# A change to a kernel

A Trainium2 kernel in raw Bass. Each change is traced through the code before it is run; then its result is given, and at the end why.

## The inputs

From the reference program:

~~~python
D_MODEL = 1024
BATCH = 1
SEQ = 1024
DEPTH = 1
HEAD_A = 64
N_HEADS_A = 8
C_A = N_HEADS_A * HEAD_A
R_DECAY = 64
R_ICLR = 64
R_VRES = 32
GN_EPS = HEAD_A * 1e-5
C_B = 512
CONV_W = 3
C_C = 512
POOL_WINDOWS = (2, 4, 8, 16)
N_POOL_GROUPS = 4
G_C = C_C // N_POOL_GROUPS
N_BRANCH = 3
BRANCH_W = 512
NORM_EPS = 1e-6
N_RWKV_IN = 4 * C_A + R_DECAY + R_ICLR
N_CONV_IN = 4 * C_B
N_POOL_IN = 2 * C_C
N_GATE_IN = N_BRANCH * D_MODEL
N_IN = N_RWKV_IN + N_CONV_IN + N_POOL_IN + N_GATE_IN
N_META = 16
CHUNK = 64
META_PAD = (-N_META) % CHUNK
N_FGROUPS = 4
FGROUP_DIM = 128
F_WIDTH = N_FGROUPS * FGROUP_DIM
N_HEADS = 8
HEAD_DK = 128
HEAD_DV = 128
QK_WIDTH = N_HEADS * HEAD_DK
V_WIDTH = N_HEADS * HEAD_DV
QKV_WIDTH = 2 * QK_WIDTH + V_WIDTH
CONV_K = 5
SPLIT_SIZES = (F_WIDTH, QKV_WIDTH, V_WIDTH, 4 * N_HEADS, D_MODEL, D_MODEL)
IN_WIDTH = sum(SPLIT_SIZES)
N_GROUPS = 8
EXPERTS_PER_GROUP = 8
N_EXPERTS = N_GROUPS * EXPERTS_PER_GROUP
TOP_K = 2
D_EXPERT = 256
def setup_inputs(seed=0):
    out = dict(first_inputs(seed))
    for name, value in second_inputs(seed + 1).items():
        if name != "x":
            out[name + "_2"] = value
    return out
def setup_inputs(seed=0):
    import zlib
    import numpy as np
    out = dict(_drawn_inputs(seed))
    spreads = {}
    factors = {'rwkv_w_up': 8.0,
     'rwkv_a0': 3.107,
     'rwkv_gn_b': 4.422,
     'a_log_bwd_2': 2.744,
     'out_norm_g_2': 3.628,
     'b_router_group_2': 17.89,
     'b_router_expert_2': 23.167}
    for name, (base, spread) in spreads.items():
        noise = np.random.default_rng([zlib.crc32(name.encode()), seed]).standard_normal(out[name].shape)
        drawn = base * np.exp(spread * noise) if base else spread * noise
        out[name] = jnp.asarray(drawn.astype(out[name].dtype))
    for name, factor in factors.items():
        out[name] = (out[name] * factor).astype(out[name].dtype)
    return out
~~~

## The kernel

This version passes the check below. Parts that the changes do not touch are left out, as marked.

~~~python
from contextlib import ExitStack, nullcontext
import numpy as np
import concourse.bass as bass
from concourse import mybir
F32 = mybir.dt.float32
I32 = mybir.dt.int32
F32R = mybir.dt.float32r
ALU = mybir.AluOpType
ACT = mybir.ActivationFunctionType
AX = mybir.AxisListType
ds = bass.ds
P = 128
# ... lines 13 to 15 left out
SEQ = 1024
N_META = 16
LEN = SEQ + N_META
C_BR = 512
CT = C_BR // P
# ... lines 21 to 28 left out
RCH = SEQ // RC
# ... lines 30 to 52 left out
N_PRE = 12
# ... lines 54 to 70 left out
    def __init__(self, eng, sem, base=0):
        self.eng, self.sem, self.base, self.n = eng, sem, base, 0
# ... lines 73 to 78 left out
        self.sem, self.keys, self.n = sem, keys, len(keys)
# ... lines 80 to 94 left out
class Beside:
# ... lines 96 to 98 left out
    def upto(self, place):
        while self.place is not None and self.place <= place:
            self.place = next(self.program, None)
END = 1 << 20
class Stage:
    def __init__(self, nc, ctx, name):
        self.nc, self.ctx, self.name, self.taken = nc, ctx, name, []
        ctx.callback(self.give_back)
    def give_back(self):
        self.nc.clear_and_free_semaphores(self.taken)
        self.nc.all_engine_barrier()
    def sb(self, name, shape, dt=F32):
        return self.ctx.enter_context(self.nc.sbuf_tensor(f"{self.name}_{name}_sb", shape, dt))
    def ps(self, name, shape, dt=F32):
        return self.ctx.enter_context(self.nc.psum_tensor(f"{self.name}_{name}_ps", shape, dt))
    def sem(self, name):
        self.taken.append(self.nc.alloc_semaphore(name=f"{self.name}_{name}"))
        return self.taken[-1]
    def sems(self, name, n=2):
        return [self.sem(f"{name}{k}") for k in range(n)]
class Projection:
    def __init__(self, nc, ctx, name, kept, n_tok, w, dst):
        st = Stage(nc, ctx, name)
# ... lines 122 to 133 left out
        self.stored = st.sems("stored")
# ... lines 135 to 147 left out
class Stretch:
# ... lines 149 to 153 left out
        self.mm_done, self.evac, self.stored = stream.mm_done, stream.evac, stream.stored
        self.tiles = [(column + u * P, n * P) for column, n in ranges for u in range(n)]
        self.per = len(self.tiles)
# ... lines 157 to 171 left out
    def load(self, sp, i, u, width=P, column=None):
        s = self.place(u)
        sp.wait_ge(self.w_split, self.number(i, u) + 1)
        at = self.column_of(i, u, width) if column is None else slice(column, column + width)
# ... lines 176 to 256 left out
def norm_project(nc, name, src, n_tok, rows, gain, stream, stretches, ident_d, rms_d, beside=None):
    n_tiles = n_tok // rows
    h_hi, h_lo = stream.h_hi, stream.h_lo
    with ExitStack() as ctx:
        st = Stage(nc, ctx, name)
# ... lines 262 to 283 left out
        for tiles, _, _ in stretches:
            tiles.psum = lambda s, n: bank[:, 4 * s + n, :]
        extra = beside(st, ident, bank, x_in, xn_rdy, n_tiles) if beside else None
        def each_tile(eng, step, peel=False):
# ... lines 288 to 295 left out
            for tiles, width, after in stretches:
                opened = peel and tiles is first and tiles.turns > 1
# ... lines 298 to 308 left out
        whole = [-(-(a + m) // rows) for a, m in (first.pcs[n] for n in early)]
# ... lines 310 to 395 left out
        def _(pe):
# ... lines 397 to 423 left out
            def multiply(tiles, i, u, width, after, at):
                begun = len(early) if tiles is first and isinstance(i, int) and i == u == 0 else 0
                tiles.product(pe, i, u, width, between=(lambda n: more.upto((at, n))) if more else None, begun=begun)
            each_tile(pe, multiply, peel=True)
def conv_branch(nc, pT, conv_w, ybT, tiles):
    with ExitStack() as ctx:
        st = Stage(nc, ctx, "conv")
        tiles.bank_in(st)
        assert tiles.per == CT
        W = conv_w.shape[1]
        pad = W - 1
        inp = st.sb("bcuz", [P, 2, 4, SEQ])
        taps = st.sb("taps", [P, CT, W])
        cu = st.sb("cu", [P, pad + SEQ])
        y = st.sb("y", [P, 2, SEQ])
        sz = st.sb("silu_z", [P, 2, SEQ])
        o = st.sb("o", [P, 2, SEQ])
# ... lines 441 to 445 left out
        stored = st.sems("stored")
# ... lines 447 to 449 left out
        def _(sp):
            sp.dma_start(taps[:, :, :], conv_w.rearrange("(j p) w -> p j w", p=P)).then_inc(tp, 16)
            for j in range(CT):
                if j == 2:
                    tiles.load(sp, 0, CT - 1)
# ... lines 455 to 459 left out
            tiles.load(sp, 0, CT)
# ... lines 461 to 465 left out
        def _(act):
            def gate(j):
# ... lines 468 to 470 left out
                act.activation(sz[:, j % 2, :], inp[:, j % 2, 3, :], ACT.Silu).then_inc(silu, 1)
            def put(j):
                act.wait_ge(out_rdy, j + 1)
                act.dma_start(ybT[j * P:(j + 1) * P, :], o[:, j % 2, :]).then_inc(stored[j % 2], 16)
            gate(0)
            for j in range(CT):
                if j < CT - 1:
# ... lines 478 to 480 left out
            tiles.store(act, 0, CT - 1)
            for q in stored:
                act.wait_ge(q, 16 * (CT // 2))
        @block.vector
        def _(dve):
# ... lines 486 to 489 left out
            for j in range(CT):
# ... lines 491 to 493 left out
                c.then(dve.tensor_tensor(cu[:, pad:pad + SEQ], inp[:, s, 1, :], inp[:, s, 2, :], ALU.mult))
                c.then(dve.tensor_scalar(y[:, 0, :], cu[:, 0:SEQ], taps[:, j, 0:1], None, ALU.mult))
                for k in range(1, W):
                    c.then(dve.scalar_tensor_tensor(y[:, k % 2, :], cu[:, k:k + SEQ], taps[:, j, k:k + 1],
# ... lines 498 to 503 left out
                dve.tensor_tensor(o[:, s, :], y[:, W % 2, :], sz[:, s, :], ALU.mult).then_inc(out_rdy, 1)
                if j + 2 < CT:
                    tiles.split(dve, 0, j + 2)
            tiles.split(dve, 0, CT)
def pool_branch(nc, pT, pool_w, pool_scale, inv_cnt_d, ycT, tiles, opening):
    with ExitStack() as ctx:
        st = Stage(nc, ctx, "pool")
        tiles.bank_in(st)
        G = len(POOL_WINDOWS)
        pad = max(POOL_WINDOWS)
        u = st.sb("u", [P, G, pad + SEQ])
        z = st.sb("z", [P, G, SEQ])
# ... lines 516 to 518 left out
        sums = st.sb("sums", [P, 2, pad + SEQ])
        edge = st.sb("edge", [P, pad])
        pooled = st.sb("pooled", [P, G, SEQ])
        sz = st.sb("silu_z", [P, G, SEQ])
        o = st.sb("o", [P, G, SEQ])
# ... lines 524 to 533 left out
        stored = st.sem("stored")
        block = ctx.enter_context(nc.Block())
        @block.sync
        def _(sp):
# ... lines 538 to 550 left out
            for g in range(G):
                sp.wait_ge(out_rdy, g + 1)
                sp.dma_start(ycT[g * P:(g + 1) * P, :], o[:, g, :]).then_inc(stored, 16)
            sp.wait_ge(stored, 16 * G)
        @block.scalar
        def _(act):
            for g in range(G):
                act.wait_ge(z_ld[g], 16)
                act.activation(sz[:, g, :], z[:, g, :], ACT.Silu).then_inc(silu, 1)
# ... lines 560 to 562 left out
        def _(dve):
# ... lines 564 to 566 left out
            def finish(g):
                dve.wait_ge(silu, g + 1)
                dve.wait_ge(mixed, g + 1)
                for h in range(2):
                    last = dve.scalar_tensor_tensor(o[:, g, h * 512:(h + 1) * 512], ps[:, g % 2, h, :], scale[:, g:g + 1],
                                                    sz[:, g, h * 512:(h + 1) * 512], ALU.mult, ALU.mult)
                last.then_inc(out_rdy, 1)
            for g, win in enumerate(POOL_WINDOWS):
                dve.wait_ge(u_ld[g], 16)
                src, k, n = u[:, g, :], 1, 0
                while k < win:
                    c.then(dve.tensor_tensor(sums[:, n, pad:], src[:, pad:], src[:, pad - k:pad + SEQ - k], ALU.add))
# ... lines 579 to 607 left out
def rwkv_prepare(nc, pT, prm, blockones_d, chunk_mask_d, ar_d, bk_d, v_d, wc_d, bonus_d, sz_d, tiles):
    columns, mu_lora, w_up, a_up = prm
    with ExitStack() as ctx:
        st = Stage(nc, ctx, "prep")
        tiles.bank_in(st)
        N = SEQ
# ... lines 614 to 638 left out
        sz = sh[:, 3, :]
# ... lines 640 to 659 left out
        stored = st.sem("stored")
# ... lines 661 to 664 left out
        def _(sp):
# ... lines 666 to 670 left out
            with sp.Fori(0, CT) as j:
# ... lines 672 to 685 left out
                sp.dma_start(bonus_d[ds(j * P, P), :], bon[:, :]).then_inc(stored, 16)
                sp.dma_start(sz_d[ds(j * P, P), :], sz).then_inc(stored, 16)
            sp.wait_ge(stored, 96 * (CT + 1))
        @block.scalar
        def _(act):
# ... lines 691 to 693 left out
            with act.Fori(0, CT) as j:
# ... lines 695 to 704 left out
                act.activation(sz, sz, ACT.Silu).then_inc(z_rdy, 1)
# ... lines 706 to 716 left out
        def _(pe):
            with pe.Fori(0, CT) as j:
# ... lines 719 to 741 left out
        def _(dve):
# ... lines 743 to 751 left out
            with dve.Fori(0, CT) as j:
# ... lines 753 to 798 left out
class ScanOpening:
    SLOTS = 4
    def __init__(self, nc, ctx, ar_d, bk_d, v_d):
        st = Stage(nc, ctx, "scan_opening")
        self.ar = st.sb("ar", [P, self.SLOTS, CT, 2, RC])
        self.bk = st.sb("bk", [P, self.SLOTS, CT, 2, RC])
        self.v = st.sb("v", [P, self.SLOTS, CT, RC])
# ... lines 806 to 815 left out
def rwkv_scan(nc, opening, wc_d, masks_d, yT_d, tiles):
    NP = CT
# ... lines 818 to 821 left out
    with ExitStack() as ctx:
        st = Stage(nc, ctx, "scan")
        masks = st.sb("masks", [P, 4, RC])
        assert SLOTS == opening.SLOTS and NP == CT
        ar, bk, vb = opening.ar, opening.bk, opening.v
        wc = st.sb("wc", [P, NP, RCH])
        S = st.sb("S", [P, 2, NP, RC])
# ... lines 829 to 842 left out
        tiles.psum = lambda s, n: bank[:, TILE_B + n, :]
# ... lines 844 to 848 left out
        stored = st.sems("y_stored")
# ... lines 850 to 852 left out
        order = [("gb",), ("nT",), ("tok",), ("v",), ("gk",), ("NT", 1), ("gv",)]
# ... lines 854 to 900 left out
        def _(t):
# ... lines 902 to 912 left out
            def together(*some):
                lasts = [None] * len(some)
                going = list(enumerate(some))
                while going:
                    for k, one in list(going):
                        last = next(one, None)
                        if last is None:
# ... lines 920 to 1115 left out
                    dr.step(v.tensor_tensor(S[:, 1 - s, :, :], S[:, 1 - s, :, :], wc[:, :, c:c + 1].broadcast_to([P, NP, RC]), ALU.mult), "S")
# ... lines 1117 to 1146 left out
        def _(a):
# ... lines 1148 to 1150 left out
            y_v = yT_d.rearrange("(p c) (n t) -> c n p t", c=P, t=RC)
# ... lines 1152 to 1168 left out
                    ac.step(a.activation(gv[:, s, :, :], region(B_B, 0, NP, RC), ACT.Copy), x)
                elif x == "NT":
                    r, = w
                    pe.wait(a, c, *key)
                    if r < ROUNDS:
                        to, of = nn[:, r % 2, pairs[0], :, :].rearrange("p a x t -> p (a x t)"), bank[:, A_B, 0:2 * HERE * RC]
                    else:
                        to, of = nn[:, r % 2, pairs[0], 1, :], region(A_B, 0, HERE, RC)
                    ac.step(a.activation(to, of, ACT.Copy), *key)
                else:
                    px.wait(a, c, *key)
                    ac.step(a.activation(pp[:, s, pairs[1], :], region(B_B + 1, 0, HERE, RC), ACT.Copy), *key)
            def put(c):
                s = c % 2
                dr.wait(a, c, "Y")
                a.dma_start(y_v[:, c:c + 1, :, :].rearrange("c n p t -> c (n p) t"), yo[:, s, :, :]).then_inc(stored[s], 16)
            for key in ac_keys:
                prepare(0, key)
            for c in range(RCH):
                more = iter(ac_keys if c + 1 < RCH else ())
                def upto(*key):
                    for k in more:
                        prepare(c + 1, k)
                        if k == key:
                            return
                pr.wait(a, c, "U")
                ar_.step(a.activation(U[:, :, :], region(R_B, 0, NP, RC), ACT.Copy), "U")
                upto("gv")
                pr.wait(a, c, "Y")
                if c >= 2:
                    a.wait_ge(stored[c % 2], 16 * (c // 2))
                ar_.step(a.activation(yo[:, c % 2, :, :], region(R_B, 0, NP, RC), ACT.Copy), "Y")
                upto("NT", 2)
                put(c)
                upto("P", 1)
                if c < tiles.per:
                    tiles.store_first(a, 0, c, first_done, first_free)
                upto("P", ROUNDS)
                if c < tiles.per:
                    tiles.store_second(a, 0, c, first_free)
            for q in stored:
                a.wait_ge(q, 16 * (RCH // 2))
        @block.gpsimd
        def _(g):
            go.begin(g)
            g.wait_ge(cst, 32)
            for c in range(RCH):
                for r in rounds:
                    dv.wait(g, c, "NT", r)
                    if r > 2:
                        px.wait(g, c, "P", r - 2)
                    elif r == 1 and c:
# ... lines 1221 to 1227 stand in the diff
        assert tiles.per == 2 and CT == 4
        N = SEQ
        blk = st.sb("blockmean", [P, P])
        y = st.sb("y", [P, CT, N])
        bon = st.sb("bonus", [P, CT, N])
        sz = st.sb("silu_z", [P, CT, N])
        par = st.sb("par", [P, 2, CT])
        eps = st.sb("eps", [P, 1])
        sq = st.sb("sq", [P, 2, N])
        rn = st.sb("rn", [P, 2, N])
        mean = st.ps("mean", [P, 2, 2, 512])
        var = mean
        cst = st.sem("consts_loaded")
        blk_ld = st.sem("blockmean_loaded")
        y_ld = st.sems("y_loaded", CT)
        bz_ld = st.sems("bonus_and_z_loaded", CT)
        mean_rdy = st.sem("mean_ready")
        d_rdy = st.sem("deviation_ready")
        sq_rdy = st.sem("square_ready")
        var_rdy = st.sem("var_ready")
        ln_rdy = st.sem("ln_ready")
# ... lines 1249 to 1255 stand in the diff
        @block.sync
        def _(sp):
            sp.dma_start(y[:, 0, :], yT_d[rows(0), :]).then_inc(y_ld[0], 16)
            sp.dma_start(y[:, 1, :], yT_d[rows(1), :]).then_inc(y_ld[1], 16)
            sp.dma_start(blk[:, :], blockmean_d).then_inc(blk_ld, 16)
            tiles.load(sp, 0, 1)
            for j in range(2, CT):
                sp.dma_start(y[:, j, :], yT_d[rows(j), :]).then_inc(y_ld[j], 16)
            sp.dma_start(eps[:, :], gn_eps_d).then_inc(cst, 16)
            sp.dma_start(par[:, 0, :], gn_w).then_inc(cst, 16)
            sp.dma_start(par[:, 1, :], gn_b).then_inc(cst, 16)
            for j in range(CT):
                for dst, src in ((bon, bonus_d), (sz, sz_d)):
                    sp.dma_start(dst[:, j, :], src[rows(j), :]).then_inc(bz_ld[j], 16)
        @block.tensor
        def _(pe):
            def means(j):
                pe.wait_ge(y_ld[j], 16)
                if j >= 2:
                    pe.wait_ge(ln_rdy, j - 1)
                for h in half:
                    last = pe.matmul(mean[:, j % 2, h.start // 512, :], blk[:, :], y[:, j, h], start=True, stop=True)
                last.then_inc(mean_rdy, 1)
            def variances(j):
                pe.wait_ge(sq_rdy, j + 1)
                for h in half:
                    last = pe.matmul(var[:, j % 2, h.start // 512, :], blk[:, :], sq[:, j % 2, h], start=True, stop=True)
                last.then_inc(var_rdy, 1)
            def first_means(n):
                pe.wait_ge(blk_ld, 16)
                means(0)
                means(1)
            def last_variances(n):
                variances(2)
                variances(3)
            tiles.product(pe, 0, 0, between=first_means)
            variances(0)
            variances(1)
            means(2)
            means(3)
            tiles.product(pe, 0, 1, between=last_variances)
        @block.scalar
        def _(act):
            def squares(j):
                act.wait_ge(d_rdy, j + 1)
                if j >= 2:
                    act.wait_ge(var_rdy, j - 1)
                act.activation(sq[:, j % 2, :], y[:, j, :], ACT.Square).then_inc(sq_rdy, 1)
            def logs(j):
                act.wait_ge(var_rdy, j + 1)
                if j >= 2:
                    act.wait_ge(step, 2 * (j - 2) + 1)
                for h in half:
                    last = act.activation(rn[:, j % 2, h], var[:, j % 2, h.start // 512, :], ACT.Ln, bias=eps[:, 0:1])
                last.then_inc(ln_rdy, 1)
            def roots(j):
                act.wait_ge(ln_rdy, j + 1)
# ... lines 1313 to 1319 stand in the diff
                if j == 0:
                    tiles.store(act, 0, 0)
                    act.wait_ge(cst, 48)
                for k in (j, j + 1):
                    logs(k)
                for k in (j, j + 1):
                    roots(k)
            put(0)
            put(1)
# ... lines 1329 to 1335 stand in the diff
            def deviations(j):
                dve.wait_ge(mean_rdy, j + 1)
                for h in half:
                    last = dve.tensor_tensor(y[:, j, h], y[:, j, h], mean[:, j % 2, h.start // 512, :], ALU.subtract)
                last.then_inc(d_rdy, 1)
            def outputs(j):
                dve.wait_ge(root, j + 1)
                dve.wait_ge(sq_rdy, j + 1)
                c = Steps(dve, step, 2 * j)
                c.then(dve.scalar_tensor_tensor(y[:, j, :], y[:, j, :], par[:, 0, j:j + 1], rn[:, j % 2, :], ALU.mult, ALU.mult))
                dve.wait_ge(bz_ld[j], 32)
                c.then(dve.scalar_tensor_tensor(y[:, j, :], y[:, j, :], par[:, 1, j:j + 1], bon[:, j, :], ALU.add, ALU.add))
                dve.tensor_tensor(sz[:, j, :], y[:, j, :], sz[:, j, :], ALU.mult).then_inc(out_rdy, 1)
            tiles.split(dve, 0, 1)
            for j in range(2):
                deviations(j)
            for j in range(2, CT):
                deviations(j)
            dve.wait_ge(cst, 48)
# ... lines 1355 to 1361 stand in the diff
    n_tiles = n_tok // rows
    kts = [w.shape[0] // P for w, _ in branches]
    with ExitStack() as ctx:
        st = Stage(nc, ctx, name)
        KY = sum(kts)
        RAW = 5 if router else 6
        if experts:
            y_hi, y_lo, raw = experts.y_hi, experts.y_lo, experts.raw
        else:
            y_hi = st.sb("y_hi", [P, KY, n_tok], F32R)
            y_lo = st.sb("y_lo", [P, KY, n_tok], F32R)
            raw = st.sb("raw", [P, RAW, n_tok])
        wb = st.sb("wb", [P, 2, max(kts), P])
        wb_hi = st.sb("wb_hi", [P, 2, max(kts), P], F32R)
        wb_lo = st.sb("wb_lo", [P, 2, max(kts), P], F32R)
        gate = st.sb("gate", [P, 2, n_tok])
        tmp = st.sb("tmp", [P, n_tok])
        acc = st.sb("acc", [P, n_tok]) if router else None
        mT = st.sb("mT", [P, KT, n_tok])
        neghalf = st.sb("neghalf", [P, 1])
        ssq = st.sb("ssq", [P, 2, 2])
        ms = st.sb("ms", [P, 2])
        rstd = st.sb("rstd", [P, 2])
        flat = lambda z: z[:, :, :].rearrange("p k t -> p (k t)")
        wo_hi = flat(y_hi)[:, 0:KT * D].rearrange("p (k d) -> p k d", k=KT)
        wo_lo = flat(y_lo)[:, 0:KT * D].rearrange("p (k d) -> p k d", k=KT)
        if max(kts) == KT:
            stg_hi, stg_lo = wb_hi[:, :, :, 0:rows], wb_lo[:, :, :, 0:rows]
        else:
            stg_hi = st.sb("stg_hi", [P, 2, KT, rows], F32R)
            stg_lo = st.sb("stg_lo", [P, 2, KT, rows], F32R)
        res = st.sb("res", [P, 2, D])
        wo_raw = [raw[:, k, 0:D] for k in range(RAW)] + [res[:, s, :] for s in range(2)] + ([acc[:, 0:D]] if router else [])
        assert len(wo_raw) == KT
        wo_place = [min(n for n in range(NB) if sum(kts[:n + 1]) * n_tok >= (k + 1) * D) for k in range(KT)]
        early = [k for k in range(KT) if wo_place[k] < NB - 1]
        assert all(wo_place[k] <= k // 4 for k in early)
        gain = st.sb("gain", [P, D]) if post_gain is not None else None
        if router:
            assert post_gain is None and max(kts) == KT and n_tok >= D
            r_gain_d, w_rg, b_rg, w_re, b_re, ident_d, rms_d, hn_d, chosen, low_ids, low_ids_d = router
            ident = st.sb("ident", [P, P])
            rms_cols = st.sb("rms_cols", [P, 2])
            wr = st.sb("w_router", [P, KT, N_LOG])
            bias = st.sb("bias", [P, N_LOG])
            lg = st.sb("tile_logits", [P, 2, N_LOG + N_CHO])
            masked = st.sb("tile_masked", [P, N_EXP])
            ranked = st.sb("tile_ranked", [P, N_EXP])
            taken = st.sb("tile_taken", [P, N_EXP])
            g_rank = st.sb("tile_group_ranked", [P, N_GRP])
            g_off = st.sb("tile_group_off", [P, N_GRP])
            picked = st.sb("tile_picked", [P, 3])
            route_step = st.sem("route_step")
# ... lines 1415 to 1417 left out
            hnT = wb[:, :, :, 0:rows]
# ... lines 1419 to 1441 left out
        parts = [(n, k) for n in range(NB) for k in range(kts[n])]
        upto = [sum(kts[:n + 1]) for n in range(NB)]
# ... lines 1444 to 1486 left out
        stored = st.sems("out_stored")
        copied = st.sem("copied")
        block = ctx.enter_context(nc.Block())
        k0 = [sum(kts[:n]) for n in range(NB)]
        n_units = KT * NB
# ... lines 1492 to 1494 left out
        beside_branch = [[k for k in early if n and k // 4 == n - 1] for n in range(NB)]
        def units(eng, step, first=True, opened=None, behind_first=None, spare=None):
            last = KT // 2 - 1
            for n in range(NB):
                ends = n == NB - 1
# ... lines 1500 to 1521 left out
        def _(sp):
            column = lambda i, s: ds(i * (2 * P) + s * P, P)
            def load_weights(n, i, s):
                sp.wait_ge(wb_split, number(n, i, s) + 1)
                sp.dma_start(wb[:, s, 0:kts[n], :],
                             branches[n][0].rearrange("(k p) d -> p k d", p=P)[:, :, column(i, s)]).then_inc(wb_ld[s], 16)
            def load_unit(unit, behind):
# ... lines 1529 to 1532 left out
                sp.dma_start(gate[:, s, :], gates[n][column(i, s), :]).then_inc(gate_ld[s], 16)
            def load_consts():
                if copy:
                    sp.dma_start(*copy).then_inc(copied, 16)
                if post_gain is not None:
                    sp.dma_start(gain[:, :], post_gain.rearrange("(a d) -> a d", a=1).broadcast_to([P, D])).then_inc(gain_ld, 16)
                sp.dma_start(neghalf[:, :], neghalf_d).then_inc(neghalf_ld, 16)
# ... lines 1540 to 1555 left out
            if experts:
                experts.load_consts(sp)
                sp.wait_ge(prod, n_units + 2)
                for e in range(2):
                    experts.load_gate_up(sp, e, e)
                    experts.load_down(sp, e, e)
# ... lines 1562 to 1566 left out
            if experts:
                sp.wait_ge(o_done, n_tiles)
                for e in range(2, TURN):
                    experts.load_gate_up(sp, e, e)
            if copy:
                sp.wait_ge(copied, 16)
        @block.tensor
        def _(pe):
            pe.sem_inc(prod, 2)
            def multiply(unit, behind):
                n, i, s = unit
                opening = isinstance(i, int) and (n, i, s) == (0, 0, 0)
                closing = behind is None
# ... lines 1580 to 1583 left out
                for c, (a, w) in enumerate(pcs):
                    for k in range(kts[n]):
                        if opening and c == 0:
                            wait_split(pe, k + 1)
                        for z, (w_, y_) in enumerate(((wb_hi, y_hi), (wb_hi, y_lo), (wb_lo, y_hi))):
                            last = pe.matmul(bank[:, 4 * s + c, 0:w], w_[:, s, k, :], y_[:, k0[n] + k, a:a + w],
                                             start=(k == 0 and z == 0), stop=(k == kts[n] - 1 and z == 2))
# ... lines 1591 to 1605 left out
                                wait_w_out(pe, k + 1)
                            for z, (m_, w_) in enumerate(((stg_hi, wo_hi), (stg_hi, wo_lo), (stg_lo, wo_hi))):
                                last = pe.matmul(bank[:rows, 4 * s + c, :], m_[:, s, k, :], w_[:, k, c * 512:(c + 1) * 512],
                                                 start=(k == 0 and z == 0), stop=(k == KT - 1 and z == 2))
                last.then_inc(o_done, 1)
            def transpose_hn(i, s, first=False):
                pe.wait_ge(hn_rdy, 2 * i + s + 1)
                if not first:
                    pe.wait_ge(hnT_rdy, 2 * i + s - 1)
                    pe.wait_ge(lg_rdy, 2 * i + s - 1)
                for k in range(KT):
                    last = pe.transpose(bank[:, 4 * s + 2 + k // 4, (k % 4) * rows:(k % 4 + 1) * rows], hn[:rows, s, k * P:(k + 1) * P],
                                        ident[:rows, :rows])
                last.then_inc(tr_done, 1)
            def logits(i, s):
                pe.wait_ge(hnT_rdy, 2 * i + s + 1)
                for k in range(KT):
                    last = pe.matmul(bank[:rows, 4 * s + 2, LG_AT:LG_AT + N_LOG], hnT[:, s, k, :], wr[:, k, :], start=(k == 0), stop=(k == KT - 1))
                last.then_inc(lg_done, 1)
            turns = n_tiles // 2
            if not router:
                for s in range(2):
                    out_product(0, s)
                with pe.Fori(0, turns - 1) as i:
                    for s in range(2):
                        out_product(i + 1, s)
            else:
                out_product(0, 0)
                out_product(0, 1)
                pe.wait_ge(rt_ld, n_router)
                transpose_hn(0, 0, first=True)
                out_product(1, 0)
                transpose_hn(0, 1, first=True)
                logits(0, 0)
                out_product(1, 1)
                transpose_hn(1, 0)
                logits(0, 1)
                with pe.Fori(0, turns - 2) as i:
                    out_product(i + 2, 0)
                    transpose_hn(i + 1, 1)
                    logits(i + 1, 0)
                    out_product(i + 2, 1)
                    transpose_hn(i + 2, 0)
                    logits(i + 1, 1)
                transpose_hn(turns - 1, 1)
                logits(turns - 1, 0)
                logits(turns - 1, 1)
        @block.scalar
        def _(act):
            for q in stored:
                act.sem_inc(q, 16)
            def load_y(j):
# ... lines 1658 to 1663 stand in the diff
                act.wait_ge(gate_ld[s], pair_loads(n, i))
                act.activation(gate[:, s, :], gate[:, s, :], ACT.Sigmoid).then_inc(sig, 1)
            for j in range(kts[0]):
                load_y(j)
            for j in range(KY):
                if j in gate_at:
                    open_gate((0, 0, gate_at.index(j)), None)
                act.wait_ge(y_ld[j % RAW], 16 * (j // RAW) + 16)
                act.activation(y_hi[:, j, :], raw[:, j % RAW, :], ACT.Copy).then_inc(y_hi_rdy, 1)
                if j == 0:
                    for ahead in range(kts[0], RAW):
                        load_y(ahead)
                if 2 <= j < KY - RAW + 2:
                    load_y(j + RAW - 2)
            def cast_w_out(k):
                act.wait_ge(wo_ld[k], 16)
                place_free(act, k)
                act.activation(wo_hi[:, k, :], wo_raw[k], ACT.Copy).then_inc(wo_hi_rdy, 1)
            def load_w_out():
                wait_split(act, len(parts))
                for k in range(KT):
                    act.dma_start(wo_raw[k], w_out[k * P:(k + 1) * P, :]).then_inc(wo_ld[k], 16)
            units(act, open_gate, first=False, behind_first=load_w_out, spare=cast_w_out)
            for k in range(len(early), KT):
                cast_w_out(k)
            def store_out(i, s):
                act.wait_ge(o_rdy, 2 * i + s + 3)
                act.dma_start(resid_out[ds(i * (2 * rows) + s * rows, rows), :], res[:rows, s, :]).then_inc(stored[s], 16)
            def take_hnT(i, s, first=False):
                act.wait_ge(tr_done, 2 * i + s + 1)
                if not first:
                    act.wait_ge(lg_done, 2 * i + s - 1)
                for b in range(2):
                    last = act.activation(hnT[:, s, 4 * b:4 * b + 4, :], bank[:, 4 * s + 2 + b, 0:4 * rows].rearrange("p (k r) -> p k r", k=4),
                                          ACT.Copy)
                last.then_inc(hnT_rdy, 1)
            def norm(i, s, take_before):
                store_out(i, s)
                act.activation(junk[:rows, :], res[:rows, s, :], ACT.Square, scale=D ** -0.5, accum_out=r_ssq[:rows, s:s + 1]).then_inc(sq_rdy, 1)
                take_before()
                act.wait_ge(hn_rdy, 2 * i + s + 1)
                act.dma_start(hn_d[ds(i * (2 * rows) + s * rows, rows), :], hn[:rows, s, :]).then_inc(hn_st[s], 16)
            turns = n_tiles // 2
            if not router:
                with act.Fori(0, turns) as i:
                    for s in range(2):
                        if post_gain is not None:
                            act.wait_ge(o_done, 2 * i + s + 1)
                            act.wait_ge(o_rdy, 2 * i + s + 1)
                            for c in range(2):
                                last = act.activation(bank[:rows, 4 * s + 2 + c, :], bank[:rows, 4 * s + c, :], ACT.Square,
                                                      accum_out=ssq[:rows, s, c:c + 1])
# ... lines 1716 to 1731 left out
        def _(pool):
# ... lines 1733 to 1744 left out
            if post_gain is not None:
                with pool.Fori(0, n_tiles // 2) as i:
                    for s in range(2):
                        pool.wait_ge(ms_rdy, 2 * i + s + 1)
                        pool.tensor_tensor(rstd[:rows, s:s + 1], ms[:rows, s:s + 1], neghalf[:rows, :], ALU.pow).then_inc(rstd_rdy, 1)
# ... lines 1750 to 1758 left out
        def _(dve):
# ... lines 1760 to 1763 left out
            def split_unit(n, i, s):
                at = number(n, i, s)
                k = kts[n]
                dve.wait_ge(wb_ld[s], pair_loads(n, i))
                dve.wait_ge(prod, at + 1)
                dve.tensor_copy(wb_hi[:, s, 0:k, :], wb[:, s, 0:k, :]).then_inc(wb_hi_rdy, 1)
                dve.wait_ge(wb_hi_rdy, at + 1)
                dve.tensor_tensor(wb_lo[:, s, 0:k, :], wb[:, s, 0:k, :], wb_hi[:, s, 0:k, :].bitcast(F32), ALU.subtract).then_inc(wb_split, 1)
            def close_unit():
                n, i, s = NB - 1, KT // 2 - 1, 1
# ... lines 1774 to 1803 left out
            def gate_unit(unit, behind):
                if behind is None:
# ... lines 1806 to 1809 left out
            def merge_unit(n, i, s):
# ... lines 1811 to 1817 left out
                if n:
                    dve.wait_ge(used, at + 3)
                    ins = dve.tensor_tensor(total(0, n_tok), total(0, n_tok), tmp[:, :], ALU.add)
                    if n < NB - 1:
# ... lines 1822 to 1827 left out
            for j in range(KY):
                if j == kts[0]:
# ... lines 1830 to 1857 left out
            if post_gain is not None:
                dve.wait_ge(gain_ld, 16)
            def finish(i, s):
# ... lines 1861 to 1863 left out
                if post_gain is None:
# ... lines 1865 to 1943 left out
def heads_qkv(nc, p2T, taps_d, ones_d, eps_d, qT_d, kT_d, vT_d, tiles, opening):
    with ExitStack() as ctx:
        st = Stage(nc, ctx, "qkv")
        tiles.bank_in(st)
        N, W = LEN, taps_d.shape[1]
# ... lines 1949 to 1969 left out
        stored = st.sem("stored")
# ... lines 1971 to 2106 left out
def fourier_and_decays(p2T, tile_stored, chan_d, fold_d, yfT, alog_d, dtb_d, dirs_d, chunk_mask_d, gc_d, tot_d, etot_d, sc_d):
    def beside(st, ident, bank, x_in, x_used, n_x):
        N, H, Q = LEN, LEN // 2, LEN // 4
        G = F_W // P
# ... lines 2111 to 2151 left out
        stored = st.sem("decays_stored")
        n_ld = 16 * 8
        rows = p2T[AB_AT:GF_AT, :].rearrange("(d w h) t -> w d h t", d=2, w=2)
# ... lines 2155 to 2166 left out
        order = (SE, CE, SO, CO)
# ... lines 2168 to 2358 left out
class DeltaOpening:
    def __init__(self, nc, ctx, gc_d, etot_d, sc_d, dmask_d, strict_d, ident_d, eye_d, gout_d):
        st = Stage(nc, ctx, "dlt_opening")
        R, N = ROWS, LEN
# ... lines 2363 to 2386 left out
def delta_scan(nc, p2T, qT_d, kT_d, vT_d, opening, ydT):
    R, N, H = ROWS, LEN, HEADS
# ... lines 2389 to 2391 left out
    rows = (slice(0, CA), slice(CA, R))
    PLACES = 3 * NCH
    with ExitStack() as ctx:
        st = Stage(nc, ctx, "dlt")
# ... lines 2396 to 2398 left out
        neghalf = st.sb("neghalf", [R, NCH])
# ... lines 2400 to 2415 left out
        S = st.sb("S", [P, 2, 2, P])
# ... lines 2417 to 2432 left out
        stored = st.sem("y_stored")
# ... lines 2434 to 2795 left out
        def _(v):
            for plan in (va, vb, vx, vr, vd):
                plan.begin(v)
            v.memset(neghalf[:, :], -0.5).then_inc(neghalf_rdy, 1)
# ... lines 2800 to 2839 left out
                    vb.step(v.tensor_tensor(pc[:, us(u), :], pc[:, us(u), :], blocks(P_B[0], k), ALU.add), "P", r, u)
                    px.wait(v, h, "P", r, u)
                    vx.step(v.tensor_copy(pc[:, us(u, 1), :], blocks(P_B[1], k)), "P", r, u)
# ... lines 2843 to 2916 left out
        def _(a_):
            for plan in (aa, ab, ax, ar, ad):
                plan.begin(a_)
            def prepare(h):
# ... lines 2921 to 2929 left out
                for x, *w in act_prepared:
                    yield copy_place[(x, *w)]
                    if x == "exp":
                        va.wait(a_, h, "gap", *w, 1)
                        some = dd[:, w[0], hs(w[1]), :]
                        aa.step(a_.activation(some, some, ACT.Exp, scale=-1.0), "exp", *w)
# ... lines 2936 to 3001 left out
        def _(g_):
# ... lines 3003 to 3007 left out
            def prepare(h):
                s = h % 2
                for d, x in pairs:
                    some = nt0[:R, s, d, hs(x), 0:R]
# ... lines 3012 to 3015 left out
                    ga.step(g_.tensor_tensor(some, dd[:, d, hs(x), :], sc[:, h % 4, d, NBETA, hs(x)].unsqueeze(2).broadcast_to([R, NCH // 2, R]),
# ... lines 3017 to 3019 left out
                    ga.step(g_.tensor_tensor(some, some, strict[:, :].unsqueeze(1).broadcast_to([R, NCH // 2, R]), ALU.mult), "strict", d, x)
# ... lines 3021 to 3060 left out
            def finish(h):
# ... lines 3062 to 3066 left out
                gd.step(g_.tensor_tensor(rstd[:, :], ms[:, :], neghalf[:, :], ALU.pow), "rstd")
# ... lines 3068 to 3070 left out
class ExpertOpening:
    def __init__(self, nc, ctx, cst_d, wg_d, wu_d, wd_d):
        st = Stage(nc, ctx, "ex_opening")
# ... lines 3074 to 3093 left out
        self.before = st.sb("before", [P, P])
# ... lines 3095 to 3113 left out
def expert_order():
# ... lines 3115 to 3123 left out
    for b in range(N_FIX):
        expert_of[b] = first[b] if first[b] is not None else second[b]
# ... lines 3126 to 3128 left out
def wanted_places():
    first, second, _, blocks_of = expert_order()
    order = [k for k in range(N_PRE, N_EXP) if len(blocks_of[k]) == 2] + [k for k in range(N_PRE, N_EXP) if len(blocks_of[k]) == 1]
    place = {k: n for n, k in enumerate(order)}
    wanted = np.full((P, 2), -1.0)
    for n, ks in enumerate((first, second)):
        for b in range(N_PRE, N_FIX):
            if ks[b] is not None:
                wanted[b - N_PRE, n] = place[ks[b]]
    return wanted
def expert_blocks(nc, chosen, low_ids, opening, cst_d, hn_d, weight_d, y_d, resid2, gain_d, out):
    with ExitStack() as ctx:
        st = Stage(nc, ctx, "ex")
# ... lines 3142 to 3152 left out
        before, ones, asg_id = opening.before, opening.ones, opening.asg_id
# ... lines 3154 to 3193 left out
        OT = SEQ // P
# ... lines 3195 to 3208 left out
        some = lambda n, m: xT_flat[:, n * NT * N_PRE:(n + m) * NT * N_PRE]
        pick_pre, both_pre, own_pre, coded_pre = some(0, 2), some(2, 1), some(3, 2), some(5, 2)
# ... lines 3211 to 3259 left out
        stored = st.sems("y_stored")
# ... lines 3261 to 3273 left out
        def done(i, b, before=0):
            return i * TURN + (b + 1 + before)
        def pair(i, q, before=0):
# ... lines 3277 to 3288 left out
        def turns(eng, step, beside):
# ... lines 3290 to 3292 left out
            assert next(beside, None) is None
# ... lines 3294 to 3302 left out
        def _(sp):
# ... lines 3304 to 3336 left out
            rows = slice(N_META, LEN)
# ... lines 3338 to 3402 left out
        def _(t):
# ... lines 3404 to 3422 left out
            for m, b in ((ones, SUM_B), (before, ALL_B)):
                for u in range(2):
                    at = FILL_AT if m is ones else 0
# ... lines 3426 to 3533 left out
        def _(v):
# ... lines 3535 to 3569 left out
            def settle(a, n, at, b=IDX_B):
                some = slice(a, a + n)
                filled = bank[:, b, at:at + n]
                c.then(v.tensor_scalar(vac[:, some], filled, 0.0, float(VACANT), ALU.is_equal, ALU.mult))
                c.then(v.scalar_tensor_tensor(held[:, some], filled, -1.0, vac[:, some], ALU.add, ALU.add))
# ... lines 3575 to 3738 left out
def constants():
# ... lines 3740 to 3743 left out
    cnt = np.minimum(np.arange(1, SEQ + 1)[None, :], np.array(POOL_WINDOWS)[:, None])
# ... lines 3745 to 3750 left out
    c = {
        "ident": np.eye(P),
        "rms_cols": np.stack([np.full(P, EPS), np.full(P, -0.5)], axis=1),
        "gn_eps": np.full((P, 1), GN_EPS),
        "neghalf": np.full((P, 1), -0.5),
        "blockones": same,
        "blockmean": same / 64,
        "chunk_mask": (np.arange(SEQ) % RC != 0)[None, :],
        "masks": up_strict,
        "chunk_masks": np.tile(np.stack([m[:RC, :RC] for m in (up_strict, up, low_strict, np.eye(P))], axis=1), (2, 1, 1)),
        "inv_cnt": 1.0 / cnt,
        "ones": one,
        "chunk_mask2": (np.arange(LEN) % ROWS != 0)[None, :],
        "dirs": np.arange(HD)[:, None] // HEADS == np.arange(2)[None, :],
        "dmask": np.where(np.stack([s <= r, s >= r], axis=1), -3e38, 1e4),
        "strict": s != r,
        "eye_blocks": np.eye(P)[:, :64] + np.eye(P)[:, 64:],
        "chan": np.concatenate([np.cos(ang_c), -np.sin(ang_c)], axis=1),
        "iota": np.arange(P)[None, :],
        "wanted_places": wanted_places(),
        "low_ids": np.arange(N_EXP)[None, :] - 256.0,
        "block_steps": BT * np.arange(1, MAX_OV + 1)[None, :],
        "part": np.arange(P)[:, None],
        "asg_id": 1 + np.arange(2 * LEN).reshape(NCH, ROWS, 2).transpose(1, 2, 0).reshape(ROWS, 2 * NCH),
        "folded": folded / np.sqrt(LEN * P),
    }
    return {k: np.ascontiguousarray(v, dtype=np.float32) for k, v in c.items()}
def columns(v):
    return np.ascontiguousarray(v.reshape(-1, P).T)
def laid_out(a):
    mu = a["mu_shift"][0]
    per_channel = [a[k][0].reshape(-1) for k in ("rwkv_w0", "rwkv_a0", "rwkv_k_k", "rwkv_k_a", "rwkv_r_k")]
    return {
        "conv_taps_cols": np.ascontiguousarray(a["conv_w"][0].T),
        "pool_scale_cols": columns(a["pool_scale"][0]),
        "gn_w_cols": columns(a["rwkv_gn_w"][0]),
        "gn_b_cols": columns(a["rwkv_gn_b"][0]),
        "rwkv_columns": np.ascontiguousarray(np.stack(per_channel + list(mu[:4 * C_BR].reshape(4, C_BR)), axis=1)),
        "conv2_taps_cols": np.ascontiguousarray(a["conv_w_2"][0].T),
        "a_log_cols": np.concatenate([a["a_log_fwd_2"][0], a["a_log_bwd_2"][0]]).reshape(HD, 1),
        "dt_bias_cols": np.concatenate([a["dt_bias_fwd_2"][0], a["dt_bias_bwd_2"][0]]).reshape(HD, 1),
        "out_norm_cols": columns(a["out_norm_g_2"][0]),
        "mu_lora": np.ascontiguousarray(mu[4 * C_BR:].reshape(P, 1)),
    }
def build(nc, t, c, out):
    def scratch(name, shape, dt=F32):
        return nc.dram_tensor(f"scr_{name}", shape, dt, kind="Internal").ap()
    x = t["x"][0]
    pT = scratch("pT", [N_IN, SEQ])
    ybT = scratch("ybT", [C_BR, SEQ])
    ycT = scratch("ycT", [C_BR, SEQ])
    yaT = scratch("yaT", [C_BR, SEQ])
    ar_d = scratch("ar", [C_BR, RCH, 2 * RC])
    bk_d = scratch("bk", [C_BR, RCH, 2 * RC])
    v_d = scratch("v", [C_BR, SEQ])
    wc_d = scratch("wc", [C_BR, RCH])
    bonus_d = scratch("bonus", [C_BR, SEQ])
# ... lines 3808 to 3813 stand in the diff
        def beside(column, end):
            return stream.stretch(CT, (column, (end - column) // (CT * P)))
        norm_project(nc, "in1n", x, SEQ, P, t["pre_norm_w"][0], stream,
                     [(stream.stretch(2 * CT, (0, 2)), P, None), (stream.stretch(1, (4 * C_BR, 1)), P, N_RWKV_IN)], c["ident"], c["rms_cols"])
        prm = (t["rwkv_columns"], t["mu_lora"], t["rwkv_w_up"][0], t["rwkv_a_up"][0])
        rwkv_prepare(nc, pT, prm, c["blockones"], c["chunk_mask"], ar_d, bk_d, v_d, wc_d, bonus_d, sz_d, beside(CONV_AT, GATE_AT))
        at = GATE_AT
        def some(n):
            nonlocal at
            at += n * P
            return stream.stretch(1, (at - n * P, n))
        conv_branch(nc, pT, t["conv_taps_cols"], ybT, some(4))
        scan_ctx = ExitStack()
        scan_opening = ScanOpening(nc, scan_ctx, ar_d, bk_d, v_d)
# ... lines 3828 to 3840 stand in the diff
    gc_d = scratch("gc", [HD, LEN])
    tot_d = scratch("tot", [HD, NCH])
    etot_d = scratch("etot", [HD, NCH])
    sc_d = scratch("sc", [HD, ROWS, 6 * NCH])
    resid2 = scratch("resid2", [LEN, D])
    opening_ctx = ExitStack()
    opening = DeltaOpening(nc, opening_ctx, gc_d, etot_d, sc_d, c["dmask"], c["strict"], c["ident"], c["eye_blocks"], t["out_norm_cols"])
    with ExitStack() as kept_ctx:
        kept = [kept_ctx.enter_context(nc.sbuf_tensor(f"in2_{n}_sb", [P, KT, LEN], F32R)) for n in ("h_hi", "h_lo")]
        stream = Projection(nc, kept_ctx, "in2", kept, LEN, t["w_in_2"][0], p2T)
        head_turns = HEADS // 2
        norm_project(nc, "in2n", resid, LEN, ROWS, t["norm1_g_2"][0], stream,
                     [(stream.stretch(1, (AB_AT, 1)), 4 * HEADS, 0), (stream.stretch(Z_AT // (2 * P), (0, 2)), P, None)], c["ident"], c["rms_cols"],
                     fourier_and_decays(p2T, stream.wait_stored, c["chan"], c["folded"], yfT, t["a_log_cols"], t["dt_bias_cols"], c["dirs"],
                                        c["chunk_mask2"], gc_d, tot_d, etot_d, sc_d))
        heads_qkv(nc, p2T, t["conv2_taps_cols"], c["ones"], c["rms_cols"], qT_d, kT_d, vT_d,
                  stream.stretch(head_turns, (Z_AT, HEADS // head_turns), (GF_AT, 2 * KT // head_turns)), opening)
    with opening_ctx:
        delta_scan(nc, p2T, qT_d, kT_d, vT_d, opening, ydT)
    hn_d = scratch("hn", [LEN, D])
    weight_d = scratch("weight", [LEN, 2])
    y_d = scratch("y", [2 * LEN, D])
    with ExitStack() as logits_ctx:
        chosen = logits_ctx.enter_context(nc.sbuf_tensor("chosen_sb", [ROWS, NCH, N_GRP + N_CHO], F32))
        low_ids = logits_ctx.enter_context(nc.sbuf_tensor("low_ids_sb", [P, N_EXP], F32))
        opening = ExpertOpening(nc, logits_ctx, c, t["w_gate_e_2"][0], t["w_up_e_2"][0], t["w_down_e_2"][0])
        gate_merge_out(nc, "mix2", LEN, ROWS, [(t["w_fourier_2"][0], yfT), (t["w_delta_2"][0], ydT)],
                       [p2T[GF_AT:GF_AT + D, :], p2T[GF_AT + D:, :]], t["w_out_2"][0], None, resid, resid2, c["neghalf"],
                           router=(t["norm2_g_2"][0], t["w_router_group_2"][0], t["b_router_group_2"][0], t["w_router_expert_2"][0],
                                   t["b_router_expert_2"][0], c["ident"], c["rms_cols"], hn_d, chosen, low_ids, c["low_ids"]), experts=opening)
        expert_blocks(nc, chosen, low_ids, opening, c, hn_d, weight_d, y_d, resid2, t["final_norm_g_2"], out)
def kernel(**inputs):
    import concourse.bacc as bacc
    from concourse.bass_utils import run_bass_kernel_spmd
    nc = bacc.Bacc("TRN2", target_bir_lowering=False, num_devices=1)
    given = {k: np.ascontiguousarray(v) for k, v in inputs.items()}
    arrays, t, c = {}, {}, {}
    for aps, prefix, values in ((t, "in_", {**given, **laid_out(given)}), (c, "const_", constants())):
        for name, a in values.items():
            if a.size:
                arrays[prefix + name] = a
                aps[name] = nc.dram_tensor(prefix + name, a.shape, mybir.dt.from_np(a.dtype), kind="ExternalInput").ap()
    out = nc.dram_tensor("out", (1, SEQ, D), F32, kind="ExternalOutput").ap()
    build(nc, t, c, out[0])
    r = run_bass_kernel_spmd(nc, [arrays], core_ids=[0])
    return r.results[0]["out"]
~~~

## The check

Each version is built for the chip and then run in the instruction-level simulator with its race detector on. The run must end, and the outputs must be finite and agree with the reference within bounds. A version can fail by a data race, a semaphore race, a deadlock, NaN or inf, wrong values, a read of memory that it has not written, or a refusal by the build. The simulator fills memory that was never written with NaN and refuses most reads of bytes that still belong to an earlier tile. The race detector takes semaphore waits and drains, with what follows from them, as order. Queue order serves between TensorE's matmuls and transposes, except in the row-tile case below; on another engine it does not order a compute instruction's write after an earlier compute instruction's read, whatever the distance. It also counts as data races, when nothing orders them, two engines on one PSUM bank and 32-partition quadrant, reads included; two matmuls from different row tiles of one tiling mode into one bank and quadrant; and two Pool instructions in which different Q7 cores both read or both write the same 16 partitions, the cores being counted from each operand's start partition. A wait on an engine's compute instruction covers its earlier compute instructions. Most reads of SBUF or PSUM bytes last written under another tensor's name are refused, padding included.

## Change 1, to the kernel above

~~~diff
--- before.py
+++ after.py
@@ -1221,7 +1221,7 @@
                         px.wait(g, c - 1, "P", ROUNDS)
                     go.step(g.tensor_tensor(nti[:, r % 2, :, :], nn[:, r % 2, pairs[1], 1, :],
                                             masks[:, EYE, :].unsqueeze(1).broadcast_to([P, HERE, RC]), ALU.add), "NT", r)
-def rwkv_finish(nc, yT_d, bonus_d, sz_d, gn_w, gn_b, blockmean_d, gn_eps_d, yaT, tiles):
+def rwkv_finish(nc, yT_d, bonus_d, sz_d, gn_w, gn_b, blockmean_d, gn_eps_d, yaT, ya_stored, tiles):
     with ExitStack() as ctx:
         st = Stage(nc, ctx, "fin")
         tiles.bank_in(st)
@@ -1249,7 +1249,6 @@
         root = st.sem("root_ready")
         step = st.sem("dve_step")
         out_rdy = st.sem("out_ready")
-        stored = st.sem("stored")
         block = ctx.enter_context(nc.Block())
         rows = lambda j: slice(j * P, (j + 1) * P)
         half = [slice(h * 512, (h + 1) * 512) for h in range(2)]
@@ -1313,7 +1312,7 @@
                 act.activation(rn[:, j % 2, :], rn[:, j % 2, :], ACT.Exp, scale=-0.5).then_inc(root, 1)
             def put(j):
                 act.wait_ge(out_rdy, j + 1)
-                act.dma_start(yaT[rows(j), :], sz[:, j, :]).then_inc(stored, 16)
+                act.dma_start(yaT[rows(j), :], sz[:, j, :]).then_inc(ya_stored, 16)
             for j in (0, 2):
                 for k in (j, j + 1):
                     squares(k)
@@ -1329,7 +1328,6 @@
             tiles.store(act, 0, 1)
             put(2)
             put(3)
-            act.wait_ge(stored, 16 * CT)
             tiles.end_store(act)
         @block.vector
         def _(dve):
@@ -1355,7 +1353,7 @@
             for j in range(CT):
                 outputs(j)
 def gate_merge_out(nc, name, n_tok, rows, branches, gates, w_out, post_gain, resid_in, resid_out, neghalf_d, copy=None, router=None,
-                   experts=None):
+                   experts=None, last_stored=None):
     NB = len(branches)
     pcs = pieces(n_tok)
     NPC = len(pcs)
@@ -1658,6 +1656,8 @@
                 n, k = parts[j]
                 if j >= RAW:
                     wait_split(act, j - RAW + 1)
+                if last_stored is not None and n == NB - 1 and k == 0:
+                    act.wait_ge(last_stored, 16 * kts[n])
                 act.dma_start(raw[:, j % RAW, :], branches[n][1][k * P:(k + 1) * P, :]).then_inc(y_ld[j % RAW], 16)
             def open_gate(unit, behind):
                 n, i, s = unit
@@ -3808,6 +3808,8 @@
     sz_d = scratch("sz", [C_BR, SEQ])
     yT_d = scratch("yT", [C_BR, SEQ])
     resid = scratch("resid", [LEN, D])
+    ya_ctx = ExitStack()
+    ya_stored = Stage(nc, ya_ctx, "ya").sem("stored")
     with ExitStack() as kept_ctx:
         kept = [kept_ctx.enter_context(nc.sbuf_tensor(f"in1_{n}_sb", [P, KT, SEQ], F32R)) for n in ("h_hi", "h_lo")]
         stream = Projection(nc, kept_ctx, "in1", kept, SEQ, t["w_in"][0], pT)
@@ -3828,13 +3830,15 @@
         pool_branch(nc, pT, t["pool_w"][0], t["pool_scale_cols"], c["inv_cnt"], ycT, some(4), scan_opening)
         with scan_ctx:
             rwkv_scan(nc, scan_opening, wc_d, c["chunk_masks"], yT_d, some(14))
-        rwkv_finish(nc, yT_d, bonus_d, sz_d, t["gn_w_cols"], t["gn_b_cols"], c["blockmean"], c["gn_eps"], yaT, some(2))
+        rwkv_finish(nc, yT_d, bonus_d, sz_d, t["gn_w_cols"], t["gn_b_cols"], c["blockmean"], c["gn_eps"], yaT, ya_stored, some(2))
         assert at == N_IN
     gates = [pT[GATE_AT + n * D:GATE_AT + (n + 1) * D, :] for n in range(3)]
     wb = t["w_branch"][0]
-    gate_merge_out(nc, "mix1", SEQ, P, [(wb[n], y) for n, y in enumerate((yaT, ybT, ycT))], gates,
-                   t["w_out"][0], t["post_norm_w"][0], x, resid[N_META:, :], c["neghalf"],
-                   copy=(resid[0:N_META, :], t["meta_tokens_2"]))
+    ys = (yaT, ybT, ycT)
+    with ya_ctx:
+        gate_merge_out(nc, "mix1", SEQ, P, [(wb[n], ys[n]) for n in (1, 2, 0)], [gates[n] for n in (1, 2, 0)],
+                       t["w_out"][0], t["post_norm_w"][0], x, resid[N_META:, :], c["neghalf"],
+                       copy=(resid[0:N_META, :], t["meta_tokens_2"]), last_stored=ya_stored)
     p2T = scratch("p2T", [IN2, LEN])
     qT_d, kT_d, vT_d, ydT = (scratch(n, [HEADS * DK, LEN]) for n in ("qT", "kT", "vT", "ydT"))
     yfT = scratch("yfT", [F_W, LEN])
~~~

### Trace

1. The hunks in order:
   - `rwkv_finish` gains a `ya_stored` parameter.
   - Its own `stored` semaphore goes.
   - `put` now increments `ya_stored` by 16 per DMA out of SBUF tensor `sz` into DRAM `yaT`.
   - `act.wait_ge(stored, 16 * CT)` goes; `tiles.end_store(act)` stays.
   - `gate_merge_out` gains `last_stored`.
   - `load_y` gains a wait on it before the first tile of the last branch.
   - `build` makes a `ya` Stage holding one semaphore and passes it on.
   - mix1 runs under `ya_ctx`, with branches and gates permuted to (1, 2, 0).

2. Semaphore count. Is 64 reached, and only by these increments? `put(0)` to `put(3)` each do `.then_inc(ya_stored, 16)`, giving 64. The wait is `16 * kts[n]`, with `kts` from `w.shape[0] // P` = 512/128 = 4, so it is 64 too. Nothing else printed increments it. The full count means that all four DMAs have landed, so there is no deadlock here.

3. Placement of the new wait. `parts` is (0,0)..(0,3), (1,0)..(1,3), (2,0)..(2,3), so n == 2 and k == 0 is j = 8. `load_y` runs j = 0..3 first, then 4 and 5 at trip 0 (`range(kts[0], RAW)`, RAW = 6), then 6 at trip 2, 7 at trip 3, 8 at trip 4, and 11 at trip 7. The wait therefore precedes the load of j = 8, and 9, 10 and 11 follow it on the same issuing engine. The read of DRAM `yaT` is ordered after its writes.

4. Permutation. Branches become (wb[1], ybT), (wb[2], ycT), (wb[0], yaT), with gates [1], [2], [0]. Each product keeps its weight, input and gate, so only the order of an fp32 sum changes. `ybT` was waited for in conv (`act.wait_ge(q, 16 * (CT // 2))`) and `ycT` in pool (`sp.wait_ge(stored, 16 * G)`). This closes.

5. Lifetime of the semaphore. It belongs to the `ya` Stage, not to `fin`, so `fin`'s `clear_and_free_semaphores` leaves it alone. `ya_ctx` closes after `gate_merge_out`, whose own Stage ends in `all_engine_barrier`, and the ACT wait precedes that barrier. The clear is ordered. mix2 passes no `last_stored` and skips the wait.

6. The removed wait did a second job: it held back the end of the stage until the DMAs had read `sz`. Who guards those source bytes now? `sz` is `st.sb("silu_z", [P, CT, N])`, entered on `fin`'s ExitStack and freed when `rwkv_finish` returns. After `put(3)` the only printed ACT call is `tiles.end_store(act)`. Its body is left out, but `ya_stored` is passed neither to `tiles` nor to the stream, so it cannot wait on that semaphore. `give_back` clears semaphores and runs an engine barrier. A barrier shows that engines got that far; the Trainium skill's DMA page gives the completion semaphore as the ordering a kernel author has. The four reads of `sz` may thus still be in flight when mix1 starts.

7. Do mix1's tensors cover those bytes? An estimate per partition takes allocation as a stack.
   - Under `fin` lie h_hi and h_lo at 32768 each, 65536 in all, then the projection's buffers, p bytes. `scan_ctx` is already closed.
   - `fin` then places blk 512, y 16384 and bon 16384. `sz` spans 98816 + p to 115200 + p.

8. The value of p is in omitted lines, so a bound is needed. `pool_branch` ran with the same kept buffers and the scan opening live.
   - Opening: ar 8192, bk 8192, v 4096 = 20480 (RC = 64).
   - Pool's printed tensors: u 16640, z 16384, sums 8320, edge 64, and pooled, sz and o 49152 = 90560.
   - 65536 + 20480 + 90560 = 176576. Against about 208 KiB = 212992, p is at most 36416.

   So `sz` starts between 98816 and 135232, and it is 16384 long.

9. mix1's layout, after the kept buffers are freed (`experts` is None):
   - y_hi 0–49152, y_lo to 98304.
   - raw 6 × 4096, to 122880.
   - wb 4096 to 126976, wb_hi to 131072, wb_lo to 135168.
   - gate 8192 to 143360, tmp to 147456, then mT.

   Every possible start of `sz` lies in raw, one of the wb buffers or the beginning of gate. With p = 32768, for instance, `sz` is 131584–147968, over wb_lo, gate, tmp and the start of mT. Overlap holds at every allowed p.

10. Are the first writes of those bytes behind the new wait?
    - raw slots 0..5 are written by `load_y(0)` to `load_y(5)`, all before ACT reaches the wait at j = 8.
    - wb is loaded by SP behind `wb_split` only, and SP has no printed wait on `ya_stored`.
    - wb_hi and wb_lo come from `split_unit`, which waits on `wb_ld`, `prod` and `wb_hi_rdy`. For the first unit these need no `yaT` load, and `pe.sem_inc(prod, 2)` primes the product count.
    - gate is filled by `load_unit` on SP, some of whose waits are omitted, but the first units belong to branch 0 (`ybT`).

    None of these early writes can be placed after `ya_stored` = 64. The new wait protects `yaT` in DRAM and the trips from j = 8 on, not the reuse of SBUF at mix1's start.

11. Could other ordering rescue it? Might waiting for the projection's final store cover the puts? `tiles.store(act, 0, 1)` is issued before `put(2)` and `put(3)`, so its completion cannot cover them. The later halves, `sz[:, 2:4, :]`, span 107008 + p to 115200 + p and also meet raw, wb, gate or tmp. Sharing a queue does not help either: the Trainium skill's DMA page says DMAs through one engine are not ordered at completion and that nothing orders them across the 16 engines.

12. Other places. `eps`, `par`, `y` and `bon` in `fin` are read by engines that reach the closing barrier after their last use, and the input DMAs are all waited for (`cst`, `blk_ld`, `y_ld`, `bz_ld`). One extra live semaphore during the earlier stages is a small growth; the free count cannot be formed. No new operand is illegal for its engine.

13. Weighing. Count, index, permutation and clearing all hold. The fault is the source side of the yaT stores: DMA reads of `sz` left open across the end of the stage, with mix1's early writes landing on the same SBUF bytes and no semaphore between them. Because the detector works from order and not timing, it should report this on any schedule, before any value is compared. The forecast is a data race at the opening of mix1.

Verdict before the run: it fails with a data race (chance of passing: 6 in 100).

### Result

The version failed with a data race.

~~~text
RaceCondition: Single-core race (core 0)
WRITE(mix1_gate_sb) without proper synchronization with prior op READ(fin_silu_z_sb) that updates ya_stored to 48, but this WRITE only waited on ya_stored >= 32. Both are SDMA packets (numbered per (queue, engine) ring, over the whole run, in the order their producers registered them): prior is packets on HWDGE queue of Activation (qActDynamicHW) engines 0,1,2,3,4,5,6,7,8,9,10,11,12,13,14,15 (#89 on engine 0); current is packets on HWDGE queue of SP (qSPDynamicHW) engines 0,1,2,3,4,5,6,7,8,9,10,11,12,13,14,15 (#208 on engine 0): different DMA queues, and nothing but a waited semaphore orders p [cut]
Prior Instruction I-9690 : ACT DMACopy wait:S[fin_out_ready]>=3 out=[dt.float32@scr_yaT_set+262144:[[1024, 128], [1, 1024]]] in=[dt.float32@fin_silu_z_sb_set+2048:[[4096, 128], [1, 1024]]] queue=qActDynamicHW mode=Copy oob_is_err=True cce_op=AluOpType.bypass single_packet=False ant_dge_precooked=True  update:S[ya_stored]+=16
Current Instruction I-9800 :  SP DMACopy wait:S[mix1_unit_used]>=2 out=[dt.float32@mix1_gate_sb_set+1024:[[2048, 128], [1, 1024]]] in=[dt.float32@scr_pT_set+6553600:[[1024, 128], [1, 1024]]] queue=qSPDynamicHW mode=Copy oob_is_err=True cce_op=AluOpType.bypass single_packet=False ant_dge_precooked=True  update:S[mix1_unit_gate_loaded1]+=16
~~~

## Trying a fix

Steps 6 and 10 found this: put(2)'s ACT read of fin_silu_z_sb raises ya_stored to 48, and SP's load of mix1_gate_sb knows only 32. By step 9's layout, sz[:, 2:4, :] starts no lower than gate, so SP must wait for 64 before loading gates; tmp and mT likely follow.

~~~diff
--- before.py
+++ after.py
@@ -1529,4 +1529,6 @@
                     load_weights(*behind)
                 sp.wait_ge(used, number(*unit) + 1)
+                if last_stored is not None:
+                    sp.wait_ge(last_stored, 16 * kts[NB - 1])
                 sp.dma_start(gate[:, s, :], gates[n][column(i, s), :]).then_inc(gate_ld[s], 16)
             def load_consts():
~~~

The full count 64 now precedes every gate load, so both late reads of sz are finished. Sigmoid and, likely, the merges into tmp and mT follow through gate_ld. Opening loads of raw and wb stay ahead of the wait; the overlap with gate slot 1 puts sz[:, 2:4, :] above them. No store depends on mix1, so no deadlock arises. The main risk is an early write of tmp or mT in left-out lines. Chance of passing: 87 in 100.

The patched version passed the check.

The run confirms that the wait for 64 before the gate loads removes the race; it was not run on a chip. It cures the fault, though order for `tmp` and `mT` rests on left-out lines, as the try says. "By step 9's layout" alone does not give "no lower than gate"; the reported overlap is needed too. The first gate load, and every SP load issued after it, now comes after the last stores; later waits are redundant. The opening `raw` loads on ACT do not wait for them; which `wb` loads go ahead of the first gate load rests on left-out lines.

## Why change 1 failed

The deciding rule, from the Trainium skill's DMA page and the message: between the HWDGE queues of ACT and SP, only a waited completion semaphore orders a DMA's write after the other queue's read of the same bytes. Before change 1, `act.wait_ge(stored, 16 * CT)` held `sz` until all four stores had landed.

A chip can be harmed: the gate load may overwrite `sz` before the store reads it, corrupting `yaT` (not run).

The trace in hindsight. The forecast was right, by the real cause. Steps 6, 9 and 10 decided it.

False: step 6, "The four reads of `sz` may thus still be in flight". The message credits a count of 32, so puts 0 and 1 were covered, likely through `tiles.end_store`; puts 2 and 3 stayed open, as step 11 narrows.

Under the trace's layout, the reported overlap of `gate[:, 1, :]` with `sz[:, 2, :]` puts p between 28160 and 36352. The open half then starts at 135168 or later, so of the tensors that step 11 names, `raw` and `wb` are clear of it.

Also too broad: step 11, "Sharing a queue does not help either". Within one ring, a later packet's write comes after an earlier packet's read, so a load on the ACT rings can be ordered behind a put's reads on the same ring. That does not help the reported gate load, which runs on SP's queue. Steps 6 and 11 rested on the left-out body of `end_store`, steps 7 to 9 on stack allocation and a bound for p. The recounted sums hold. The patched version showed no second fault.

To carry over. When a wait on output DMAs is moved into a later stage, check both ends: the DRAM destination's readers, and which of the next stage's tensors reuse the SBUF source and are written before the moved wait with nothing else to order them after the DMA's reads.
